# A change to a kernel

A Trainium2 kernel in raw Bass. Each change is traced through the code before it is run; then its result is given, and at the end why.

## The inputs

From the reference program:

~~~python
D_MODEL = 2048
BATCH = 1
SEQ = 256
DEPTH = 2
CHUNK = 64
EPS = 1e-6
M_HEADS = 8
M_DV = D_MODEL // 2 // M_HEADS
M_DK = M_DV // 2
M_CONV = 4
G_HEADS = 4
G_DV = D_MODEL // 2 // G_HEADS
G_DK = G_DV // 2
G_RANK = 16
G_TAU = 16.0
S5_GROUP = 16
S5_GROUPS = D_MODEL // S5_GROUP
S5_STATE = 64
D_FF = ((8 * D_MODEL) // 3 + 127) // 128 * 128
FFN_CONV = 3
M_QK = M_HEADS * M_DK
M_V = M_HEADS * M_DV
G_QK = G_HEADS * G_DK
G_V = G_HEADS * G_DV
SPLITS = (M_QK, M_QK, M_V, M_V, M_HEADS, M_HEADS, G_QK, G_QK, G_V, G_V, G_RANK)
SPLIT_IDX = tuple(np.cumsum(SPLITS)[:-1].tolist())
IN_WIDTH = sum(SPLITS)
MIX_WIDTH = M_V + G_V
N_EVEN = (DEPTH + 1) // 2
N_ODD = DEPTH // 2
kernel_name = "hybrid_mlstm_gla_s5_streaming_encoder"
~~~

The reference program's inputs, by name, type and shape:

~~~text
x: float32 [1, 256, 2048]
norm_mix: float32 [2, 2048]
norm_ffn: float32 [2, 2048]
ffn_w_up: float32 [2, 2048, 11008]
ffn_conv_w: float32 [2, 3, 11008]
ffn_conv_b: float32 [2, 11008]
ffn_w_down: float32 [2, 5504, 2048]
norm_final: float32 [2048]
w_in: float32 [1, 2048, 6176]
m_conv_w: float32 [1, 4, 1024]
m_conv_b: float32 [1, 1024]
m_b_igate: float32 [1, 8]
m_b_fgate: float32 [1, 8]
m_head_norm: float32 [1, 1024]
g_w_gate: float32 [1, 16, 512]
g_b_gate: float32 [1, 512]
g_head_norm: float32 [1, 1024]
w_out: float32 [1, 2048, 2048]
s5_lambda_re: float32 [1, 128, 64]
s5_lambda_im: float32 [1, 128, 64]
s5_log_dt: float32 [1, 128]
s5_b_re: float32 [1, 128, 64, 16]
s5_b_im: float32 [1, 128, 64, 16]
s5_c_re: float32 [1, 128, 16, 64]
s5_c_im: float32 [1, 128, 16, 64]
s5_d: float32 [1, 2048]
s5_w_glu: float32 [1, 2048, 2048]
s5_b_glu: float32 [1, 2048]
~~~

## The kernel

This version passes the check below. Parts that the changes do not touch are left out, as marked.

~~~python
import math
from contextlib import ExitStack, contextmanager
import concourse.bass as bass
from concourse import mybir
P = 128
D = 2048
L = 256
KT = D // P
FF = ((8 * D) // 3 + P - 1) // P * P
FT = FF // P
EPS = 1e-6
M_HEADS, M_DV, M_DK = 8, 128, 64
G_HEADS, G_DV, G_DK, G_RANK, G_TAU = 4, 256, 128, 16, 16.0
HEADS = M_HEADS + G_HEADS
S5_P, S5_N = 16, 64
S5_G = D // S5_P
PAIRS = S5_G // 2
# ... lines 18 to 23 stand in the diff
LEAD = 2
DOWN_BLOCKS = [8, 7, 7, 7, 7, 7]
ROT_FREE = 19
IN_TILES = 49
B_IN, B_OUT = 0, 2 * IN_TILES
B_UP0 = B_OUT + 2 * KT
B_DN0 = B_UP0 + 4 * FT
B_GLU = B_DN0 + 6 * KT
B_UP1 = B_GLU + 2 * KT
B_DN1 = B_UP1 + 4 * FT
# ... lines 34 to 37 left out
Q_DN0 = Q_UP0 + 2 * FT
Q_GLU = Q_DN0 + KT
# ... lines 40 to 42 left out
N_GLU = N_UP0 + 2 * FT
N_UP1 = N_GLU + KT
COLS = {}
# ... lines 46 to 54 left out
class Chain:
    def __init__(self, eng, sem):
        self.eng, self.sem, self.n, self.off = eng, sem, 0, 0
# ... lines 58 to 62 left out
    def loop(self, start, end, per):
        n0 = self.n
        with self.eng.Fori(start, end) as i:
            self.off = per * (i - start)
            yield i
            assert self.n - n0 == per, f"{self.n - n0} steps in the body"
        self.n, self.off = n0 + per * (end - start), 0
def hybrid_encoder(nc, t, out):
    f32, f32r, i32, u32 = mybir.dt.float32, mybir.dt.float32r, mybir.dt.int32, mybir.dt.uint32
    ACT, ALU = mybir.ActivationFunctionType, mybir.AluOpType
    V, A, G, TE = nc.vector, nc.scalar, nc.gpsimd, nc.tensor
    MUL, ADD, SUB, MAX, MIN = ALU.mult, ALU.add, ALU.subtract, ALU.max, ALU.min
    ctx = ExitStack()
    with ctx:
        def sem(name):
            return ctx.enter_context(nc.semaphore(name))
        def sb(name, shape, dt=f32):
            return ctx.enter_context(nc.sbuf_tensor(name, shape, dt))
        s5_p = nc.dram_tensor("s5_p", [KT, P, 2 * 4 * S5_N], f32, kind="Internal").ap()
        s5_c = nc.dram_tensor("s5_c", [KT, P, 2 * 4 * T5 * S5_P], f32, kind="Internal").ap()
# ... lines 83 to 89 stand in the diff
        lo = sb("lo", [P, RING, BW], f32r)
        with ExitStack() as phase:
            def ph(name, shape, dt=f32):
                return phase.enter_context(nc.sbuf_tensor(name, shape, dt))
            bc_in = ph("bc_in", [P, 2, 2, 4, 2, S5_P])
            pt = ph("pt", [P, 2, 4, 2, T5 * S5_P])
            cp = ph("cp", [P, 2, 2, 4, T5 * S5_P])
            bbar = ph("bbar", [P, 2, 4, 2, S5_P])
            k_win = ph("k_win", [P, T5, S5_P, T5])
            pow_in = ph("pow_in", [P, PAIRS, T5, 2])
            us = ph("us", [P, T5, KT, C5])
        xx = sb("xx", [P, KT, 2, L], f32r)
        xh, xl = xx[:, :, 0, :], xx[:, :, 1, :]
        par = sb("par", [P, NCOLS])
        ident = sb("ident", [P, P])
# ... lines 105 to 111 left out
        th = sb("th", [P, 2, L])
        lowt = sb("lowt", [P, 2, L])
        sumt = sb("sumt", [P, 2, L])
        tab = sb("tab", [P, 3, 2 * L])
        cgv = sb("cgv", [P, 2, L])
        cg, cv = cgv[:, 0, :], cgv[:, 1, :]
# ... lines 118 to 124 left out
        hb_glu = sb("hb_glu", [P, KT])
        with ExitStack() as phase:
            gqk = ph("gqk", [P, 2 * G_HEADS, L])
            mqk = ph("mqk", [P, 8, L])
            vals = ph("vals", [P, 2, KT * P])
            gates = ph("gates", [P, KT, L])
            nt = ph("nt", [P, KT, L])
            decay = ph("decay", [P, G_HEADS, L])
            xk = ph("xk", [P, 2, G_HEADS, L])
            at = ph("at", [P, G_HEADS, 3, P])
            masks = ph("masks", [P, 7, P])
            a_t = ph("a_t", [P, 2, M_HEADS])
        with ExitStack() as phase:
            aa = ph("aa", [P, FT, 2, L], f32r)
            ah, al = aa[:, :, 0, :], aa[:, :, 1, :]
        with ExitStack() as phase:
            pad = ph("pad", [P, ROT_FREE, 2, L])
            rot_c = ph("rot_c", [P, PAIRS, C5])
# ... lines 143 to 154 stand in the diff
        pb = psum[2:8]
        def col(name, j=0, n=P):
            return par[0:n, COLS[name] + j:COLS[name] + j + 1]
        ones_l = ones[:, 0:1].broadcast_to([P, L])
# ... lines 159 to 163 left out
        pt_t = ut[:, 0, 0:2, :].rearrange("p a b -> p (a b)")
        bd = th[:, :, :].rearrange("p a b -> p (a b)").rearrange("p (s m d c) -> p s m d c", s=2, m=4, d=2)
        bb = lowt[:, 0, :].rearrange("p (x m c) -> p x m c", x=4, m=4)
        pq_pt = sumt[:, :, :].rearrange("p a (m c r) -> p a m c r", m=4, r=T5)
# ... lines 168 to 173 left out
        ych = uu
        turned_back = [x.rearrange("p a b -> p (a b)").rearrange("p (a z m c) -> p a z m c", a=2, z=2, m=4)
                       for x in (ut[:, 0, :, :], tab[:, 1:3, :])]
        xo = ut[:, 1, :, :].rearrange("p a b -> p (a b)").rearrange("p (s z m c) -> p s z m c", s=2, z=2, m=4)
        by_cos = (cgv[:, :, :].rearrange("p a (m c) -> p a m c", m=4),
                  tab[:, 0, :].rearrange("p (a m c) -> p a m c", a=2, m=4))
        by_sin = [acc[o][:, :].rearrange("p (a m c) -> p a m c", a=2, m=4) for o in range(2)]
# ... lines 181 to 188 stand in the diff
        zv_all = nt[:, 9:16, :].rearrange("p a b -> p (a b)").rearrange("p (n v m) -> p n v m", v=2, m=PAIRS)
        zv = lambda n: zv_all[:, n - 6, :, :]
        MAGIC = 1.5 * 2.0 ** 23
        params_in, gate_in, s5_in = sem("params_in"), sem("gate_in"), sem("s5_in")
# ... lines 193 to 195 left out
        hi_done, lo_done, block_used = sem("hi_done"), sem("lo_done"), sem("block_used")
        tile_read = sem("tile_read")
        low_done, conv_new = sem("low_done"), sem("conv_new")
        gate_new, glu_new = sem("gate_new"), sem("glu_new")
# ... lines 200 to 203 left out
        tanh_done = sem("tanh_done")
# ... lines 205 to 211 left out
        s5_dma_p, s5_dma_t = sem("s5_dma_p"), sem("s5_dma_t")
        s5_dma_c = [sem("s5_dma_c0"), sem("s5_dma_c1")]
# ... lines 214 to 224 left out
        us_new, u_out, uk_new = sem("us_new"), sem("u_out"), sem("uk_new")
        u_in = [sem(f"u_in{x}") for x in range(KT // 2)]
        p_full, c_full, t_full, rot_full = ([sem(f"{x}_full{s}") for s in range(SLOTS)] for x in ("p", "c", "t", "rot"))
        x_zero = sem("x_zero")
# ... lines 229 to 235 stand in the diff
        def act_split(a, b0, n, i, js):
            for j in js:
                s, first, per = place(b0, n, j)
                a.wait_ge(raw_full[s], 16 * first + 16 * per * i)
                if b0 + j >= RING or not isinstance(i, int):
                    a.wait_ge(block_used, b0 + j - RING + 1 + n * i)
                A.activation(hi[:, s, :], raw[:, s, :], ACT.Copy).then_inc(hi_done, 1)
        def dve_split(v, b0, n, i, js):
            for j in js:
                s, _, _ = place(b0, n, j)
                v.wait_ge(hi_done, b0 + j + 1 + n * i)
                V.tensor_tensor(lo[:, s, :], raw[:, s, :], hi[:, s, :].bitcast(f32),
                                SUB).then_inc(lo_done, 1)
        def pe_tile(p, b0, n, i, j0, q, q_i, blocks, x2, ready):
            bank = acc[q % 2]
            if q >= 2:
                p.wait_ge(tile_read, q - 1 + q_i)
            k, total = 0, sum(blocks)
            for m, nk in enumerate(blocks):
                s, _, _ = place(b0, n, j0 + m)
                p.wait_ge(lo_done, b0 + j0 + m + 1 + n * i)
                ready(k + nk)
                for x in range(nk):
                    w = slice(x * P, x * P + P)
                    if k == 0:
                        TE.matmul(bank[:, :], hi[:, s, w], x2[:, k, :, :], start=True, stop=False)
                        last = TE.matmul(bank[:, L:], lo[:, s, w], x2[:, k, 0, :], start=False, stop=False)
                    else:
                        TE.matmul(bank[:, L:], lo[:, s, w], x2[:, k, 0, :], start=False, stop=False)
                        last = TE.matmul(bank[:, :], hi[:, s, w], x2[:, k, :, :], start=False,
                                         stop=k == total - 1)
                    k += 1
                last.then_inc(block_used, 1)
        def low_half(a, q, used, **kw):
            a.wait_ge(block_used, used)
            A.activation(lowt[:, q % 2, :], acc[q % 2][:, L:], ACT.Copy, **kw).then_inc(low_done, 1)
        def joined(v, q, low):
            v.wait_ge(low_done, low)
            return V.tensor_tensor(sumt[:, q % 2, :], acc[q % 2][:, 0:L], lowt[:, q % 2, :], ADD)
        def pool_squares(g, chain, n, q0, new=tile_read):
            g.wait_ge(new, q0 + 1)
            chain(G.tensor_tensor(ssq[:, :], h[:, 0, :], h[:, 0, :], MUL))
            for i in range(1, KT - 1):
                g.wait_ge(new, q0 + 1 + i)
                chain(G.tensor_tensor(sqt[:, :], h[:, i, :], h[:, i, :], MUL))
                chain(G.tensor_tensor(ssq[:, :], ssq[:, :], sqt[:, :], ADD))
            g.wait_ge(new, q0 + KT)
# ... lines 283 to 285 left out
        def pe_norm(p, n):
            p.wait_ge(ssq_ready, n - 1)
            TE.matmul(pb[5][:, 0:L], ones[:, :], ssq[:, :], start=True, stop=True).then_inc(norm_sum, 1)
        def act_norm(a, n):
            a.wait_ge(norm_sum, n)
            A.activation(sqt_root[:, :], pb[5][:, 0:L], ACT.Sqrt, bias=col("eps"),
                         scale=1.0 / D).then_inc(norm_root, 1)
# ... lines 293 to 295 left out
        def dve_scaled(v, n, gain):
            for q in range(4):
                if q >= 2:
                    v.wait_ge(xl_new, 4 * (n - 1) + q - 1)
                for k in range(4 * q, 4 * q + 4):
                    last = V.scalar_tensor_tensor(ut[:, q % 2, k % 4, :], h[:, k, :], col(gain, k),
                                                  rstd[:, :], MUL, MUL)
                last.then_inc(u_new, 1)
# ... lines 304 to 306 left out
        def dve_low(v, n, q):
            v.wait_ge(xh_new, 4 * (n - 1) + q + 1)
            V.tensor_tensor(xl[:, 4 * q:4 * q + 4, :], ut[:, q % 2, :, :],
                            xh[:, 4 * q:4 * q + 4, :].bitcast(f32), SUB).then_inc(xl_new, 1)
        def act_high(a, n):
            for q in range(4):
                a.wait_ge(u_new, 4 * (n - 1) + q + 1)
                A.activation(xh[:, 4 * q:4 * q + 4, :], ut[:, q % 2, :, :], ACT.Copy).then_inc(xh_new, 1)
        block = ctx.enter_context(nc.Block())
        @block.sync
        def _(sp):
            sp.dma_start(lam[:, :, :], t["lam"]).then_inc(s5_in, 16)
            for q in range(4):
                sp.dma_start(h[:, 4 * q:4 * q + 4, :], t["x"][:, 4 * q:4 * q + 4, :]).then_inc(x_in[q], 16)
            sp.dma_start(par[:, :], t["par"]).then_inc(params_in, 16)
            sp.dma_start(wg, t["g_w_gate"]).then_inc(gate_in, 16)
            def fetch(b0, n, i, j, src, width):
                s, _, _ = place(b0, n, j)
                if b0 + j >= RING or not isinstance(i, int):
                    sp.wait_ge(lo_done, b0 + j - RING + 1 + n * i)
                sp.dma_start(raw[:, s, 0:width], src).then_inc(raw_full[s], 16)
# ... lines 328 to 348 left out
            def load_bc(i, s):
                kt = 2 * i + s
                if isinstance(i, int):
                    sp.wait_ge(x_free, 1)
                else:
                    sp.wait_ge(s5_kt_new, kt - 1)
                    sp.wait_ge(s5_pt_new, kt - 1)
                for part, name in enumerate(("s5_b", "s5_c")):
                    sp.dma_start(bc_in[:, s, part, :, :, :].rearrange("p m a n -> p (m a n)"),
                                 t[name][:, bass.ds(kt * 4 * 2 * S5_P, 4 * 2 * S5_P)]).then_inc(bc_full[s], 16)
# ... lines 359 to 361 left out
            fetch_columns("w_out", B_OUT, 2 * KT)
            fetch_columns("up0", B_UP0, 4 * FT)
            fetch_down("down0", B_DN0, before=load_bc, start=1)
# ... lines 365 to 378 stand in the diff
            def load_rot(kt):
                s = kt % SLOTS
                if kt >= SLOTS:
                    sp.wait_ge(xo_new, kt - SLOTS + 1)
                sp.dma_start(rot[:, s, :, :, :].rearrange("p a m c -> p a (m c)"),
                             s5_rot[kt, :, :, :]).then_inc(rot_full[s], 16)
            def load_t(kt):
                s = kt % SLOTS
                sp.wait_ge(s5_dma_t, 16 * (kt + 1))
                if kt >= SLOTS:
                    sp.wait_ge(y_done, kt - SLOTS + 1)
                sp.dma_start(t_op[:, s, :, :], s5_t[kt, :, :].rearrange("(m x) (j n) -> (x j) m n", m=4, j=T5)
                             ).then_inc(t_full[s], 16)
            def load_c(kt):
                s = kt % SLOTS
                sp.wait_ge(s5_dma_c[kt % 2], 16 * (kt // 2 + 1))
# ... lines 395 to 442 stand in the diff
            fetch_columns("up1", B_UP1, 4 * FT)
            fetch_down("down1", B_DN1)
            for q in range(4):
                sp.wait_ge(fin_new, q + 1)
                sp.dma_start(out[:, 4 * q:4 * q + 4, :], fin[:, 4 * q:4 * q + 4, :]).then_inc(out_sem, 16)
            sp.wait_ge(out_sem, 64)
        @block.gpsimd
        def _(g):
            chain = Chain(g, pool_chain)
            chain(G.memset(ident[:, :], 0.0))
            chain(G.affine_select(out=ident[:, :], in_=ident[:, :], compare_op=ALU.not_equal, fill=1.0,
# ... lines 454 to 586 left out
            for i in range(KT):
                g.wait_ge(tile_read, Q_OUT + 1 + i)
# ... lines 589 to 607 left out
            g.wait_ge(block_used, B_DN0)
# ... lines 609 to 612 left out
            g.wait_ge(al_new, FT)
# ... lines 614 to 643 left out
            def tile_squares(kt):
                g.wait_ge(tile_read, Q_DN0 + 1 + kt)
# ... lines 646 to 651 left out
                else:
                    chain(ins)
            for kt in range(KT):
                input_powers(kt)
# ... lines 656 to 662 stand in the diff
                w = turned_back[o]
                g.wait_ge(q_new, kt + 1)
                if kt >= 2:
                    g.wait_ge(xo_new, kt - 1)
                for a in range(2):
                    ins = G.tensor_tensor(w[:, a, :, :, 1:], qq[:, o, :, :, 0:C5 - 1],
                                          rot[:, s, a, :, 0:C5 - 1].unsqueeze(1).broadcast_to([P, 2, 4, C5 - 1]), MUL)
# ... lines 670 to 672 left out
                G.tensor_tensor(xo[:, o, 0, :, 1:], w[:, 0, 0, :, 1:], w[:, 1, 1, :, 1:], SUB)
                G.tensor_tensor(xo[:, o, 1, :, 1:], w[:, 0, 1, :, 1:], w[:, 1, 0, :, 1:], ADD).then_inc(xo_new, 1)
            pool_squares(g, chain, 4, 0, glu_new)
            pool_squares(g, chain, 5, Q_DN1)
        @block.scalar
        def _(a):
            chain = Chain(a, act_chain)
            for q in range(4):
# ... lines 681 to 683 left out
                A.activation(ut[:, q % 2, :, :], h[:, 4 * q:4 * q + 4, :], ACT.Square).then_inc(sq_new, 1)
# ... lines 685 to 693 left out
            A.activation(rows[:, 2, :], rows[:, 2, :], ACT.Ln, bias=col("one", n=M_HEADS)).then_inc(ln_done, 1)
            with a.Fori(0, 4) as i:
                for m in range(2):
                    act_split(a, B_IN + 4, 4, i, range(2 * m, 2 * m + 2))
                    low_half(a, 1 + m, B_IN + 4 + 2 * m + 4 * i,
                             scale=par[:, bass.ds(COLS["gqk_scale"] + 2 * i + m, 1)])
            def tanh_of_conv(i, m):
                a.wait_ge(conv_new, 1 + m + 2 * i)
                A.activation(th[:, m, :], cg[:, :], ACT.Tanh, scale=0.5).then_inc(tanh_done, 1)
# ... lines 703 to 716 left out
            A.activation(exp_m, rows[:, 4, :], ACT.Exp, scale=-1.0).then_inc(em_new, 1)
            for i in range(8):
                act_split(a, B_IN + 36, 4, i, range(2))
                a.wait_ge(gla_x, i + 1)
                A.activation(xk[:, i % 2, :, :], xk[:, i % 2, :, :], ACT.Exp,
                             scale=1.0 / G_TAU).then_inc(gla_e, 1)
                act_split(a, B_IN + 36, 4, i, range(2, 4))
                if i % 2 == 1:
                    g = i // 2
                    a.wait_ge(block_used, B_IN + 34 + V_BLOCKS * (g + 1))
                    A.activation(vals[:, 1, 4 * P * g:4 * P * (g + 1)], (pb[5] if g % 2 == 0 else acc[1])[:, :],
                                 ACT.Copy).then_inc(v_copied, 1)
            def numerators(m):
# ... lines 730 to 732 left out
                if m < M_HEADS:
                    A.activation(nt[:, m, :], pb[4][:, 0:L], ACT.Copy)
                    A.activation(sq[:, 0:L], pb[4][:, 0:L], ACT.Square).then_inc(num_read, 1)
                else:
                    x = 2 * m - M_HEADS
                    A.activation(nt[:, x:x + 2, :], pb[4][:, :].rearrange("p (a b) -> p a b", a=2), ACT.Copy)
                    A.activation(sq, pb[4][:, :], ACT.Square).then_inc(num_read, 1)
            for k in range(16):
# ... lines 741 to 752 left out
                A.activation(th[:, k % 2, :], sumt[:, (17 + k) % 2, :], ACT.Tanh,
                             scale=0.5).then_inc(tanh_done, 1)
            numerators(HEADS - 1)
            a.wait_ge(dd_new, 1)
            A.activation(rss, rss, ACT.Sqrt, bias=col("eps", n=HEADS),
                         scale=col("inv_dv", n=HEADS)).then_inc(root_rows, 1)
            for k in range(KT):
                a.wait_ge(mix_new, k + 1)
                A.activation(xh[:, k, :], ut[:, 0, k % 4, :], ACT.Copy).then_inc(mixh_new, 1)
            with a.Fori(0, KT // 2) as i:
                act_split(a, B_OUT + LEAD, 4, i, range(4))
            def ffn(b_up, b_dn, q_up, n, layer):
                act_norm(a, n)
                act_high(a, 2 + layer)
                def high(i):
                    a.wait_ge(a_new, layer * FT + i + 1)
                    A.activation(ah[:, bass.ds(i, 1), :], th[:, 1:2, :], ACT.Copy).then_inc(ah_new, 1)
                def up_pair(i, first):
# ... lines 771 to 775 left out
                    a.wait_ge(conv_new, 8 + 2 * layer * FT + 1 + 2 * i)
                    A.activation(th[:, 0, :], cg[:, :], ACT.Tanh, scale=0.5).then_inc(tanh_done, 1)
# ... lines 778 to 795 left out
                if layer == 0:
# ... lines 797 to 804 left out
                    A.activation(sqt_root[:, 0:C5], pb[5][:, 0:C5], ACT.Sqrt, bias=col("eps"),
                                 scale=1.0 / D).then_inc(norm_root, 1)
# ... lines 807 to 812 left out
            def store_c(i, s):
                kt = 2 * i + s
                a.wait_ge(s5_kt_new, kt + 1)
                a.dma_start(s5_c[kt, :, :], cp[:, s, :, :, :].rearrange("p a m n -> p (a m n)")
                            ).then_inc(s5_dma_c[s], 16)
            def gained(i, s):
                kt = 2 * i + s
                a.wait_ge(tile_read, Q_DN0 + 1 + kt)
                A.activation(us[:, :, bass.ds(kt, 1), :].squeeze(2),
                             h[:, bass.ds(kt, 1), :].squeeze(1).rearrange("p (c j) -> p j c", j=T5), ACT.Copy,
                             scale=par[:, bass.ds(COLS["g_mix1"] + kt, 1)]).then_inc(us_new, 1)
            def store_u(i):
                a.wait_ge(us_new, 2 * i + 2)
                if not (isinstance(i, int) and i == 0):
                    a.wait_ge(u_out, 16 * i)
                a.dma_start(u_dram[i, :, :].rearrange("p (j n) -> p j n", j=T5),
                            us[:, :, bass.ds(2 * i, 2), :].rearrange("p j k c -> p j (k c)")).then_inc(u_out, 16)
            def diagonal(i, s):
# ... lines 831 to 834 left out
                for two in range(2):
                    r = slice(S5_N * two, S5_N * (two + 1))
                    ins = A.activation(bd[r, s, :, :, S5_P * two:S5_P * (two + 1)], bbar[r, s, :, :, :], ACT.Copy)
                ins.then_inc(s5_bd_new, 1)
            def store_p_t(i, s):
# ... lines 840 to 854 stand in the diff
                first = isinstance(i, int)
                last_kt = (i, 0) if m else (i - 1, 1)
                if not (first and m == 0):
                    gained(*last_kt)
                diagonal(i, m)
                act_split(a, B_DN0 + LEAD, 12, i, range(6 * m + 2, 6 * m + 4))
# ... lines 861 to 864 left out
                act_split(a, B_DN0 + LEAD, 12, i, range(6 * m + 4, 6 * m + 6))
# ... lines 866 to 868 left out
            def steps_of(kt):
                if kt >= 2:
                    a.wait_ge(q_new, kt - 1)
                A.activation(rdat[:, kt % 2, :, 1:], r_step[:, 4 * kt:4 * kt + 4].unsqueeze(2).broadcast_to(
                    [P, 4, C5 - 1]), ACT.Copy).then_inc(r_new, 1)
            def gelu(x):
                a.wait_ge(y_done, 2 * x + 2)
# ... lines 876 to 884 stand in the diff
            for kt in range(KT + 2):
                if kt + 2 < KT:
                    steps_of(kt + 2)
                if kt >= 3 and kt % 2 == 1:
                    gelu((kt - 3) // 2)
# ... lines 890 to 903 stand in the diff
        def _(v):
            chain = Chain(v, dve_chain)
            LN2 = (0.693359375, -2.12194440e-4)
# ... lines 907 to 909 left out
            chain(V.tensor_scalar(z(1), z(1), MAGIC, None, SUB))
            for part in LN2:
                chain(V.scalar_tensor_tensor(z(0), z(1), -part, z(0), MUL, ADD))
# ... lines 913 to 928 left out
            v.wait_ge(block_used, 2)
            V.tensor_scalar(rows[:, 0, :], acc[0][0:8, 0:L], col("b_i", n=8), None, ADD)
            V.tensor_scalar(rows[:, 1, :], acc[0][32:40, 0:L], col("b_f", n=8), None, ADD)
            V.tensor_scalar(glr, acc[0][64:80, 0:L], 1.0, None, MUL).then_inc(tile_read, 1)
# ... lines 933 to 939 left out
            with v.Fori(0, 4) as i:
                for m in range(2):
                    dve_split(v, B_IN + 4, 4, i, range(2 * m, 2 * m + 2))
                    v.wait_ge(low_done, 1 + m + 2 * i)
                    V.scalar_tensor_tensor(gqk[:, 2 * i + m, :], acc[(1 + m) % 2][:, 0:L],
                                           par[:, bass.ds(COLS["gqk_scale"] + 2 * i + m, 1)],
                                           lowt[:, (1 + m) % 2, :], MUL, ADD).then_inc(tile_read, 1)
# ... lines 947 to 958 left out
            def conv(q, low, used, o, base, taps):
                joined(v, q, low).then_inc(tile_read, 1)
                v.wait_ge(tile_read, used)
# ... lines 962 to 971 left out
            def silu(i, m):
                v.wait_ge(tanh_done, 1 + m + 2 * i)
# ... lines 974 to 1135 left out
            def output_products(i, s, part):
                kt = 2 * i + s
                cr, ci = bc_in[:, s, 1, :, 0, :], bc_in[:, s, 1, :, 1, :]
                for d, (x, y) in enumerate(((cr, 2 * part), (ci, 1 - part))):
                    last = V.tensor_tensor(
                        pq_cp[:, d], x.unsqueeze(3).broadcast_to([P, 4, S5_P, T5]),
                        powers[:, bass.ds(4 * kt, 4), 0:T5, y].unsqueeze(2).broadcast_to([P, 4, S5_P, T5]), MUL)
                last.then_inc(s5_cq_new, 1)
# ... lines 1144 to 1146 left out
            def down_and_form(i, s):
# ... lines 1148 to 1151 left out
                if not first:
                    v.wait_ge(s5_kt_turned, kt - 1)
                    v.wait_ge(s5_dma_c[s], 16 * i)
# ... lines 1155 to 1167 left out
            v.wait_ge(block_used, B_GLU)
            V.tensor_scalar(hb_glu[:, :], par[:, COLS["b_glu"]:COLS["b_glu"] + KT], 0.5, None, MUL)
            V.memset(lowt[:, :, :].rearrange("p s (m c) -> p (s m) c", c=C5)[:, :, 0], 0.0).then_inc(x_zero, 1)
# ... lines 1171 to 1178 left out
            def rotate_in(kt):
                s, o = kt % SLOTS, kt % 2
                v.wait_ge(x_done, kt + 1)
                v.wait_ge(rot_full[s], 16 * (kt // SLOTS) + 16)
# ... lines 1183 to 1188 left out
            def turned(kt):
# ... lines 1190 to 1192 left out
                V.tensor_tensor(by_sin[o][:, 0], by_cos[o][:, 1], by_sin[o][:, 0], SUB).then_inc(in_new, 1)
            def scan(kt):
# ... lines 1195 to 1197 left out
                if kt >= 2:
                    v.wait_ge(xo_new, kt - 1)
                for part in range(2):
                    ins = V.tensor_tensor_scan(qq[:, o, part, :, :].rearrange("p m c -> p (m c)"),
# ... lines 1202 to 1210 stand in the diff
            for kt in range(KT):
                if kt < KT:
                    turned(kt)
                if kt + 1 < KT:
                    rotate_in(kt + 1)
                if kt < KT:
                    scan(kt)
                if kt in (0, 3, 6):
                    scaled(kt // 3 + 1, 0, 4)
# ... lines 1220 to 1237 stand in the diff
                for k in range(4 * q, 4 * q + 4):
                    ins = V.scalar_tensor_tensor(fin[:, k, :], h[:, k, :], col("g_final", k), rstd[:, :], MUL, MUL)
                ins.then_inc(fin_new, 1)
        @block.tensor
        def _(p):
            p.wait_ge(consts_ready, 1)
            for q in range(4):
                p.wait_ge(sq_new, q + 1)
                for k in range(4):
                    last = TE.matmul(pb[5][:, 0:L], ones[:, :], ut[:, q % 2, k, :], start=q == 0 and k == 0,
                                     stop=q == 3 and k == 3)
                last.then_inc(sq_used if q < 3 else norm_sum, 1)
            def u_ready(n):
                return lambda k: p.wait_ge(xl_new, 4 * (n - 1) + -(-k // 4))
            always = lambda k: None
            two = [BT, BT]
            for j in range(2):
                p.wait_ge(lo_done, j + 1)
                u_ready(1)(BT * j + BT)
                for x in range(BT):
                    k, w = BT * j + x, slice(x * P, x * P + P)
                    TE.matmul(acc[0][:, 0:L], hi[:, j, w], xx[:, k, 0, :], start=k == 0, stop=False)
                    TE.matmul(acc[0][:, 0:L], hi[:, j, w], xx[:, k, 1, :], start=False, stop=False)
                    last = TE.matmul(acc[0][:, 0:L], lo[:, j, w], xx[:, k, 0, :], start=False, stop=k == KT - 1)
                last.then_inc(block_used, 1)
            p.wait_ge(gate_in, 16)
            p.wait_ge(tile_read, 1)
            for x in range(G_HEADS):
# ... lines 1266 to 1273 stand in the diff
            def value_blocks(g, js):
                banks = pb[4:6] if g % 2 == 0 else acc
                if js[0] == 0:
                    if g == 1:
                        p.wait_ge(tile_read, 17)
# ... lines 1279 to 1281 left out
                for j in js:
                    b = B_IN + 34 + V_BLOCKS * g + j
                    s, _, _ = place(b, 4, 0)
                    p.wait_ge(lo_done, b + 1)
                    for x in range(2):
                        k, w = 2 * j + x, slice(x * 4 * P, (x + 1) * 4 * P)
                        for half in range(2):
# ... lines 1289 to 1291 left out
                            last = TE.matmul(banks[half][:, :], xl[:, k, r], hi[:, s, w], start=False,
                                             stop=k == KT - 1)
                    last.then_inc(block_used, 1)
            p.wait_ge(rows_new, 1)
            for half in range(2):
                last = TE.transpose(pb[3][:, half * M_HEADS:(half + 1) * M_HEADS],
                                    rows[:, 3, half * P:(half + 1) * P], ident[0:M_HEADS, 0:M_HEADS])
            last.then_inc(a_turned, 1)
            def gla_level(m):
# ... lines 1301 to 1307 left out
                for x in range(G_HEADS):
                    if m == 0:
                        last = TE.matmul(pb[0][:, x * P:(x + 1) * P], xk[:, 0, x, 0:P], xk[:, 0, x, P:L],
                                         start=True, stop=True)
                        continue
                    for c in range(2):
                        w = slice(c * P, (c + 1) * P)
                        lhs, rhs = (xk[:, s, x, w], xk[:, s, x, w]) if m < 8 else (gqk[:, 4 + x, w], gqk[:, x, w])
                        last = TE.matmul(pb[2 * s + x // 2][:, (x % 2 * 2 + c) * P:(x % 2 * 2 + c + 1) * P],
                                         lhs, rhs, start=True, stop=True)
                last.then_inc(gla_mm, 1)
# ... lines 1319 to 1337 left out
            def squares(m):
                p.wait_ge(num_read, m + 1)
                for e in range(1 if m < M_HEADS else 2):
                    last = TE.matmul(pb[5][0:HEADS, L:], select(m), sq[:, e * L:(e + 1) * L], start=False,
                                     stop=m == HEADS - 1 and e == 1, skip_group_check=True)
                last.then_inc(rows_done, 1)
# ... lines 1344 to 1359 left out
            def gla_head(m):
                squares(M_HEADS + m - 1)
                for e in range(2):
# ... lines 1363 to 1365 left out
                    last = TE.matmul(pb[4][:, e * L + P:(e + 1) * L], vals[:, 1, vs], at[:, m, 2, :],
                                     start=False, stop=True, skip_group_check=True)
                last.then_inc(num_done, 1)
# ... lines 1369 to 1388 left out
            pairs_of_tiles(B_OUT, Q_OUT, KT // 2, xx, lambda k: p.wait_ge(mixl_new, k))
            def ffn(b_up, b_dn, q_up, q_dn, n, layer):
                pe_norm(p, n)
                pairs_of_tiles(b_up, q_up, FT, xx, u_ready(2 + layer))
                def down(i, m):
                    pe_tile(p, b_dn, 12, i, 6 * m, q_dn + m, 2 * i, DOWN_BLOCKS, aa,
                            lambda k: p.wait_ge(al_new, layer * FT + k))
# ... lines 1396 to 1407 left out
            halves = [slice(S5_N * two, S5_N * (two + 1)) for two in range(2)]
            def kt_turn(i, s, wait):
# ... lines 1410 to 1415 left out
                for m in range(4):
                    for part in range(2):
                        TE.matmul(pb[2][32 * m:32 * m + 32, 0:T5 * S5_P], bd[:, s, m, part, :],
# ... lines 1419 to 1430 stand in the diff
            for j in range(T5):
                last = TE.matmul(pb[5][:, 0:C5], steps[:, j, :, :, :].rearrange("p w q r -> p (w q r)"),
                                 ssq[:, :].rearrange("p (c j) -> p j c", j=T5)[:, j], start=j == 0, stop=j == T5 - 1)
            last.then_inc(norm_sum, 1)
            def chunk_states(kt):
                s = kt % SLOTS
                p.wait_ge(p_full[s], 16 * (kt // SLOTS) + 16)
# ... lines 1438 to 1440 left out
                for part in range(2):
                    for m in range(4):
                        for r in halves:
                            last = TE.matmul(states[(kt + 1) % 3][r, part * L + m * C5:part * L + (m + 1) * C5],
                                             p_op[r, s, 4 * part + m, :], uu[r, kt // 4, m, kt % 4, :],
                                             start=True, stop=True)
                last.then_inc(x_done, 1)
            def chunk_outputs(kt):
                s, o, bank = kt % SLOTS, kt % 2, pb[kt // 2 % 2]
                p.wait_ge(t_full[s], 16 * (kt // SLOTS) + 16)
                if o == 0 and kt >= 4:
                    p.wait_ge(yg_pair, kt // 2 - 1)
                cols = [slice(m * 2 * C5 + o * C5, m * 2 * C5 + (o + 1) * C5) for m in range(4)]
                for m in range(4):
                    for r in halves:
                        TE.matmul(bank[r, cols[m]], t_op[r, s, m, :], uu[r, kt // 4, m, kt % 4, :],
                                  start=o == 0 and m == 0, stop=False, skip_group_check=True)
                p.wait_ge(c_full[s], 16 * (kt // SLOTS) + 16)
                p.wait_ge(xo_new, kt + 1)
                for m in range(4):
                    for part in range(2):
                        for r in halves:
                            last = TE.matmul(bank[r, cols[m]], c_op[r, s, 4 * part + m, :], xo[r, o, part, m, :],
                                             start=False, stop=part == 1, skip_group_check=True)
                last.then_inc(y_done, 1)
            chunk_states(0)
# ... lines 1467 to 1478 stand in the diff
    import numpy as np
    k, n = w.shape
    w = w.reshape(k // (BT * P), BT, P, columns, P).transpose(3, 0, 2, 1, 4)
    return np.ascontiguousarray(w).reshape(columns * (k // (BT * P)), P, BW)
# ... lines 1483 to 1485 left out
def lay_out(inp):
# ... lines 1487 to 1494 left out
    gate = np.zeros((D, P), z)
# ... lines 1496 to 1553 left out
~~~

## The check

Each version is built for the chip and then run in the instruction-level simulator with its race detector on. The run must end, and the outputs must be finite and agree with the reference within bounds. A version can fail by a data race, a semaphore race, a deadlock, NaN or inf, wrong values, a read of memory that it has not written, or a refusal by the build. The simulator fills memory that was never written with NaN and refuses most reads of bytes that still belong to an earlier tile. The race detector takes semaphore waits and drains, with what follows from them, as order. Queue order serves between TensorE's matmuls and transposes, except in the row-tile case below; on another engine it does not order a compute instruction's write after an earlier compute instruction's read, whatever the distance. It also counts as data races, when nothing orders them, two engines on one PSUM bank and 32-partition quadrant, reads included; two matmuls from different row tiles of one tiling mode into one bank and quadrant; and two Pool instructions in which different Q7 cores both read or both write the same 16 partitions, the cores being counted from each operand's start partition. A wait on an engine's compute instruction covers its earlier compute instructions. Most reads of SBUF or PSUM bytes last written under another tensor's name are refused, padding included.

## Change 1, to the kernel above

~~~diff
--- before.py
+++ after.py
@@ -18,6 +18,7 @@
 T5 = 4
 C5 = L // T5
 SLOTS = 4
+Y_PARTS = [(0, 4), (4, 8), (8, 12), (12, 14), (14, 16)]
 BT = 8
 BW = BT * P
 RING = 4
@@ -83,7 +84,6 @@
         s5_t = nc.dram_tensor("s5_t", [KT, P, T5 * S5_P * T5], f32, kind="Internal").ap()
         s5_rot = nc.dram_tensor("s5_rot", [KT, P, 2, 4 * C5], f32, kind="Internal").ap()
         u_dram = nc.dram_tensor("u_dram", [KT // 2, P, T5 * 2 * C5], f32, kind="Internal").ap()
-        y_dram = nc.dram_tensor("y_dram", [4, 4, P, 4 * C5], f32, kind="Internal").ap()
         h = sb("h", [P, KT, L])
         raw = sb("raw", [P, RING, BW])
         hi = sb("hi", [P, RING, BW], f32r)
@@ -143,12 +143,12 @@
             rot_s = ph("rot_s", [P, PAIRS, C5])
             rot_t = ph("rot_t", [P, 2, PAIRS * C5 // 2])
         with ExitStack() as phase:
+            p_op = ph("p_op", [P, SLOTS, 4 * 2, S5_N])
+            rot = ph("rot", [P, SLOTS, 2, 4, C5])
+            t_op = ph("t_op", [P, SLOTS, 4, T5 * S5_P])
+            c_op = ph("c_op", [P, SLOTS, 2 * 4, T5 * S5_P])
             uu = ph("uu", [P, 4, 4, 4, C5])
             yg = ph("yg", [P, 4, 4, 4, C5])
-            p_op = ph("p_op", [P, SLOTS, 4 * 2, S5_N])
-            c_op = ph("c_op", [P, SLOTS, 2 * 4, T5 * S5_P])
-            t_op = ph("t_op", [P, SLOTS, 4, T5 * S5_P])
-            rot = ph("rot", [P, SLOTS, 2, 4, C5])
             qq = ph("qq", [P, 2, 2, 4, C5])
         psum = [ctx.enter_context(nc.psum_tensor(f"bank{i}", [P, 512], f32)) for i in range(8)]
         acc = psum[0:2]
@@ -181,8 +181,8 @@
         rdat = lowt[:, :, :].rearrange("p s (m c) -> p s m c", m=4)
         states = pb[2:5]
         rr5 = rstd[:, 0:C5]
-        def tiles(x, q):
-            return x[:, 4 * q:4 * q + 4, :].rearrange("p k (j c) -> p j k c", j=T5)
+        def tiles(x, k0, k1):
+            return x[:, k0:k1, :].rearrange("p k (j c) -> p j k c", j=T5)
         z5 = nt[:, 2:8, :].rearrange("p a b -> p (a b)").rearrange("p (n m) -> p n m", m=PAIRS)
         z = lambda n: z5[:, n, :]
         lam = nt[:, 8, 0:3 * PAIRS].rearrange("p (a m) -> p a m", a=3)
@@ -229,7 +229,7 @@
         x_done, x_read, in_new = sem("x_done"), sem("x_read"), sem("in_new")
         r_new, q_new, xo_new = sem("r_new"), sem("q_new"), sem("xo_new")
         y_done, yg_pair = sem("y_done"), sem("yg_pair")
-        ys_out, ys_in = ([sem(f"{x}{q}") for q in range(4)] for x in ("ys_out", "ys_in"))
+        ys_in = [sem(f"ys_in{x}") for x in range(len(Y_PARTS))]
         glh_new, gll_new = sem("glh_new"), sem("gll_new")
         def place(b0, n, j):
             return (b0 + j) % RING, (b0 + j) // RING + 1, n // RING
@@ -365,14 +365,13 @@
             w = t["glu"]
             for j in range(2):
                 fetch(B_GLU, 4, 0, j, w[j, :, :], BW)
-            sp.wait_ge(block_used, B_GLU)
             def load_u(x):
                 sp.wait_ge(u_out, 16 * (x + 1))
                 sp.dma_start(uu[:, x // 2, :, x % 2 * 2:x % 2 * 2 + 2, :].rearrange("p m k c -> p m (k c)"),
                              u_dram[x, :, :].rearrange("(m x) (j n) -> (x j) m n", m=4, j=T5)).then_inc(u_in[x], 16)
             def load_p(kt):
                 s = kt % SLOTS
-                sp.wait_ge(s5_dma_p, 16 * (kt + 1))
+                sp.wait_ge(s5_dma_p, 32 * (kt + 1))
                 if kt >= SLOTS:
                     sp.wait_ge(x_done, kt - SLOTS + 1)
                 sp.dma_start(p_op[:, s, :, :].rearrange("p x n -> p (x n)"), s5_p[kt, :, :]).then_inc(p_full[s], 16)
@@ -395,48 +394,42 @@
                 if kt >= SLOTS:
                     sp.wait_ge(y_done, kt - SLOTS + 1)
                 sp.dma_start(c_op[:, s, :, :].rearrange("p x n -> p (x n)"), s5_c[kt, :, :]).then_inc(c_full[s], 16)
-            def store_y(q):
-                sp.wait_ge(yg_pair, 2 * q + 2)
-                sp.dma_start(y_dram[q, :, :, :].rearrange("m x n -> x m n"),
-                             yg[:, q, :, :, :].rearrange("p m k c -> p m (k c)")).then_inc(ys_out[q], 16)
-            def load_y(q):
-                sp.wait_ge(ys_out[q], 16)
-                sp.dma_start(ych[:, q, :, :, :].rearrange("p j k c -> p (j k c)"),
-                             y_dram[q, :, :, :].rearrange("m (x j) n -> (m x) (j n)", j=T5)).then_inc(ys_in[q], 16)
-            load_p(0)
-            load_u(0)
-            load_rot(0)
-            load_p(1)
-            load_u(1)
-            load_rot(1)
-            for kt in range(2):
+            def move_y(x):
+                k0, k1 = Y_PARTS[x]
+                sp.wait_ge(yg_pair, k1 // 2)
+                for m in range(4):
+                    sp.dma_start(ych[2 * S5_P * m:2 * S5_P * (m + 1), k0 // 4, :, k0 % 4:k0 % 4 + k1 - k0, :]
+                                 .rearrange("p j k c -> p j (k c)"),
+                                 yg[:, k0 // 4, m, k0 % 4:k0 % 4 + k1 - k0, :].rearrange("p k c -> p (k c)")
+                                 ).then_inc(ys_in[x], 16)
+            def freed(groups):
+                sp.wait_ge(block_used, B_GLU - len(DOWN_BLOCKS) + groups)
+            freed(1)
+            for kt in range(SLOTS):
+                load_p(kt)
+                load_rot(kt)
+            freed(2)
+            for kt in range(SLOTS):
                 load_t(kt)
                 load_c(kt)
-                load_p(kt + 2)
-                load_u(kt + 2)
-                load_rot(kt + 2)
-            for kt in range(2, SLOTS):
-                load_t(kt)
-                load_c(kt)
-                load_u(kt + 2)
+            freed(3)
+            for x in range(KT // 2):
+                load_u(x)
+            for kt in range(SLOTS, SLOTS + 3):
+                load_p(kt)
             for kt in range(SLOTS, KT):
-                load_p(kt)
+                if kt + 3 < KT:
+                    load_p(kt + 3)
                 load_rot(kt)
-                if kt < SLOTS + 2:
-                    load_u(kt + 2)
                 load_t(kt)
                 load_c(kt)
                 if kt == 8:
                     for j in range(2, 4):
                         fetch(B_GLU, 4, 0, j, w[j, :, :], BW)
-                if kt >= 11 and kt % 4 == 3:
-                    store_y((kt - 11) // 4)
-                if kt >= 12 and kt % 4 == 0:
-                    load_y((kt - 12) // 4)
-            load_y(1)
-            for q in range(2, 4):
-                store_y(q)
-                load_y(q)
+                if kt in (8, 12):
+                    move_y(kt // 4 - 2)
+            for x in range(2, len(Y_PARTS)):
+                move_y(x)
             with sp.Fori(1, KT // 2) as i:
                 for j in range(4):
                     fetch(B_GLU, 4, i, j, w[4 * i + j, :, :], BW)
@@ -656,7 +649,7 @@
                 if kt >= 1:
                     tile_squares(kt - 1)
             tile_squares(KT - 1)
-            g.wait_ge(s5_dma_p, 16 * KT)
+            g.wait_ge(s5_dma_p, 32 * KT)
             chain(G.memset(xo.rearrange("p s z m c -> p (s z m) c")[:, :, 0], 0.0))
             for kt in range(KT):
                 s, o = kt % SLOTS, kt % 2
@@ -840,15 +833,20 @@
                 kt = 2 * i + s
                 a.wait_ge(s5_kt_turned, kt + 1)
                 if not (isinstance(i, int) and kt == 0):
-                    a.wait_ge(s5_dma_p, 16 * kt)
+                    a.wait_ge(s5_dma_p, 32 * kt)
                     a.wait_ge(s5_dma_t, 16 * kt)
-                A.activation(pt_t, pb[0][:, :], ACT.Copy)
+                A.activation(pt_t.rearrange("p (w m n) -> p m w n", w=2, m=4),
+                             pb[0][:, :].rearrange("p (m w n) -> p m w n", m=4, w=2), ACT.Copy)
                 k = pb[2][:, 0:S5_P * T5].rearrange("p (c r) -> p c r", r=T5)
                 for j in range(T5):
                     ins = A.activation(k_win[:, j, :, j:T5], k[:, :, 0:T5 - j], ACT.Copy)
                 ins.then_inc(s5_p_out, 1)
                 a.wait_ge(s5_p_out, kt + 1)
-                a.dma_start(s5_p[kt, :, :], pt_t).then_inc(s5_dma_p, 16)
+                half = 4 * S5_N
+                for part in range(2):
+                    a.dma_start(s5_p[kt, :, half * part:half * (part + 1)].rearrange("(w x) n -> x w n", w=2),
+                                pt_t[S5_N * part:S5_N * (part + 1), :].rearrange("x (w n) -> x w n", w=2)
+                                ).then_inc(s5_dma_p, 16)
                 a.dma_start(s5_t[kt, :, :], k_win[:, :, :, :].rearrange("p j c r -> p (j c r)")).then_inc(s5_dma_t, 16)
             def down_and_store(i, m):
                 act_split(a, B_DN0 + LEAD, 12, i, range(6 * m, 6 * m + 2))
@@ -876,9 +874,15 @@
                 A.activation(yg[:, x // 2, :, x % 2 * 2:x % 2 * 2 + 2, :],
                              pb[x % 2][:, :].rearrange("p (m k c) -> p m k c", m=4, k=2),
                              ACT.Gelu_apprx_tanh).then_inc(yg_pair, 1)
-            def gelu_high(q):
-                a.wait_ge(ys_in[q], 16)
-                A.activation(tiles(xh, q), ych[:, q, :, :, :], ACT.Copy).then_inc(glh_new, 1)
+            def gelu_high(x):
+                k0, k1 = Y_PARTS[x]
+                a.wait_ge(ys_in[x], 64)
+                A.activation(tiles(xh, k0, k1), ych[:, k0 // 4, :, k0 % 4:k0 % 4 + k1 - k0, :], ACT.Copy).then_inc(glh_new, 1)
+            def gate(i, m):
+                low_half(a, Q_GLU + m, B_GLU + 2 * m + 2 + 8 * i)
+                a.wait_ge(tile_read, Q_GLU + 1 + m + 4 * i)
+                A.activation(th[:, m % 2, :], sumt[:, (Q_GLU + m) % 2, :], ACT.Tanh, scale=0.5,
+                             bias=hb_glu[:, bass.ds(4 * i + m, 1)]).then_inc(tanh_done, 1)
             a.wait_ge(x_zero, 1)
             steps_of(0)
             steps_of(1)
@@ -890,14 +894,17 @@
                 if kt in (10, 14):
                     gelu_high((kt - 10) // 4)
             gelu_high(2)
+            act_split(a, B_GLU + LEAD, 8, 0, range(0, 2))
             gelu_high(3)
-            with a.Fori(0, KT // 4) as i:
+            gelu_high(4)
+            gate(0, 0)
+            for m in range(1, 4):
+                act_split(a, B_GLU + LEAD, 8, 0, range(2 * m, 2 * m + 2))
+                gate(0, m)
+            with a.Fori(1, KT // 4) as i:
                 for m in range(4):
                     act_split(a, B_GLU + LEAD, 8, i, range(2 * m, 2 * m + 2))
-                    low_half(a, Q_GLU + m, B_GLU + 2 * m + 2 + 8 * i)
-                    a.wait_ge(tile_read, Q_GLU + 1 + m + 4 * i)
-                    A.activation(th[:, m % 2, :], sumt[:, (Q_GLU + m) % 2, :], ACT.Tanh, scale=0.5,
-                                 bias=hb_glu[:, bass.ds(4 * i + m, 1)]).then_inc(tanh_done, 1)
+                    gate(i, m)
             ffn(B_UP1, B_DN1, Q_UP1, 4, 1)
             act_norm(a, 5)
         @block.vector
@@ -1202,9 +1209,20 @@
                                                rdat[:, o, :, :].rearrange("p m c -> p (m c)"),
                                                by_sin[o][:, 1 - part].rearrange("p m c -> p (m c)"), 0.0, MUL, ADD)
                 ins.then_inc(q_new, 1)
-            def gelu_low(q):
-                v.wait_ge(glh_new, q + 1)
-                V.tensor_tensor(tiles(xl, q), ych[:, q, :, :, :], tiles(xh, q).bitcast(f32), SUB).then_inc(gll_new, 1)
+            def gelu_low(x):
+                k0, k1 = Y_PARTS[x]
+                v.wait_ge(glh_new, x + 1)
+                V.tensor_tensor(tiles(xl, k0, k1), ych[:, k0 // 4, :, k0 % 4:k0 % 4 + k1 - k0, :],
+                                tiles(xh, k0, k1).bitcast(f32), SUB).then_inc(gll_new, 1)
+            def gated(i, m):
+                joined(v, Q_GLU + m, N_GLU + 1 + m + 4 * i).then_inc(tile_read, 1)
+                v.wait_ge(tanh_done, 24 + FT + 1 + m + 4 * i)
+                chain(V.scalar_tensor_tensor(cg[:, :].rearrange("p (j c) -> p j c", j=T5),
+                                             th[:, m % 2, :].rearrange("p (j c) -> p j c", j=T5), 1.0,
+                                             ych[:, bass.ds(i, 1), :, m, :].squeeze(1), ADD, MUL))
+                hv = h[:, bass.ds(4 * i + m, 1), :].squeeze(1).rearrange("p (c j) -> p j c", j=T5)
+                V.scalar_tensor_tensor(hv, cg[:, :].rearrange("p (j c) -> p j c", j=T5), 0.5, hv,
+                                       MUL, ADD).then_inc(glu_new, 1)
             scaled(0, 0, 2)
             scaled(0, 2, 4)
             rotate_in(0)
@@ -1220,18 +1238,17 @@
                 if kt in (11, 15):
                     gelu_low((kt - 11) // 4)
             gelu_low(2)
+            dve_split(v, B_GLU + LEAD, 8, 0, range(0, 2))
             gelu_low(3)
-            with chain.loop(0, KT // 4, 4) as i:
+            gelu_low(4)
+            gated(0, 0)
+            for m in range(1, 4):
+                dve_split(v, B_GLU + LEAD, 8, 0, range(2 * m, 2 * m + 2))
+                gated(0, m)
+            with chain.loop(1, KT // 4, 4) as i:
                 for m in range(4):
                     dve_split(v, B_GLU + LEAD, 8, i, range(2 * m, 2 * m + 2))
-                    joined(v, Q_GLU + m, N_GLU + 1 + m + 4 * i).then_inc(tile_read, 1)
-                    v.wait_ge(tanh_done, 24 + FT + 1 + m + 4 * i)
-                    chain(V.scalar_tensor_tensor(cg[:, :].rearrange("p (j c) -> p j c", j=T5),
-                                                 th[:, m % 2, :].rearrange("p (j c) -> p j c", j=T5), 1.0,
-                                                 ych[:, bass.ds(i, 1), :, m, :].squeeze(1), ADD, MUL))
-                    hv = h[:, bass.ds(4 * i + m, 1), :].squeeze(1).rearrange("p (c j) -> p j c", j=T5)
-                    V.scalar_tensor_tensor(hv, cg[:, :].rearrange("p (j c) -> p j c", j=T5), 0.5, hv,
-                                           MUL, ADD).then_inc(glu_new, 1)
+                    gated(i, m)
             ffn(B_UP1, B_DN1, Q_UP1, Q_DN1, 4, 1, "g_ffn1")
             dve_norm(v, chain, 5)
             for q in range(4):
@@ -1266,8 +1283,8 @@
                 last = TE.matmul(pb[x // 2][:, (x % 2) * L:(x % 2) * L + L], wg[:, x * P:(x + 1) * P], glr,
                                  start=True, stop=True)
             last.then_inc(z_done, 1)
-            def pairs_of_tiles(b0, q0, n, x2, ready):
-                with p.Fori(0, n) as i:
+            def pairs_of_tiles(b0, q0, n, x2, ready, start=0):
+                with p.Fori(start, n) as i:
                     for m in range(2):
                         pe_tile(p, b0, 4, i, 2 * m, q0 + m, 2 * i, two, x2, ready)
             pairs_of_tiles(B_IN + 2, 1, 8, xx, always)
@@ -1419,12 +1436,9 @@
                                   cp[:, s, part, m, :], start=part == 0, stop=False, skip_group_check=True)
                 TE.matmul(pb[2][:, 0:S5_P * T5].rearrange("p (c r) -> p c r", r=T5)[:, :, 0], ident[:, :],
                           skip[:, bass.ds(kt, 1), :].squeeze(1), start=False, stop=True, skip_group_check=True)
-                for part in range(2):
-                    for m in range(4):
-                        for r in halves:
-                            x = (4 * part + m) * S5_N
-                            last = TE.matmul(pb[0][r, x:x + S5_N], pt[r, s, m, part, :], ident[r, r],
-                                             start=True, stop=True)
+                for m in range(4):
+                    last = TE.transpose(pb[0][:, m * P:(m + 1) * P], pt[:, s, m, :, :].rearrange("p a n -> p (a n)"),
+                                        ident[:, :])
                 last.then_inc(s5_kt_turned, 1)
             ffn(B_UP0, B_DN0, Q_UP0, Q_DN0, 2, 0)
             p.wait_ge(ssq_ready, 2)
@@ -1467,12 +1481,35 @@
             chunk_states(1)
             p.wait_ge(s5_p_out, KT)
             chunk_states(2)
-            for kt in range(3, KT + 3):
+            for kt in range(3, KT + 2):
                 if kt < KT:
                     chunk_states(kt)
                 chunk_outputs(kt - 3)
+            def glu_part(m, k0, k1):
+                bank = acc[(Q_GLU + m) % 2]
+                for k in range(k0, k1):
+                    s, _, _ = place(B_GLU, 4, 2 * m + k // BT)
+                    w = slice(k % BT * P, k % BT * P + P)
+                    if k % BT == 0:
+                        p.wait_ge(lo_done, B_GLU + 2 * m + k // BT + 1)
+                    for x, (k_first, _) in enumerate(Y_PARTS):
+                        if k == k_first:
+                            p.wait_ge(gll_new, x + 1)
+                    if k == 0:
+                        TE.matmul(bank[:, :], hi[:, s, w], xx[:, k, :, :], start=True, stop=False)
+                        last = TE.matmul(bank[:, L:], lo[:, s, w], xx[:, k, 0, :], start=False, stop=False)
+                    else:
+                        TE.matmul(bank[:, L:], lo[:, s, w], xx[:, k, 0, :], start=False, stop=False)
+                        last = TE.matmul(bank[:, :], hi[:, s, w], xx[:, k, :, :], start=False, stop=k == KT - 1)
+                return last
             p.wait_ge(q_new, KT)
-            pairs_of_tiles(B_GLU, Q_GLU, KT // 2, xx, lambda k: p.wait_ge(gll_new, -(-k // 4)))
+            glu_part(0, 0, 8).then_inc(block_used, 1)
+            chunk_outputs(KT - 1)
+            glu_part(0, 8, 12)
+            glu_part(1, 0, 12)
+            glu_part(0, 12, KT).then_inc(block_used, 1)
+            glu_part(1, 12, KT).then_inc(block_used, 2)
+            pairs_of_tiles(B_GLU, Q_GLU, KT // 2, xx, always, start=1)
             ffn(B_UP1, B_DN1, Q_UP1, Q_DN1, 4, 1)
             pe_norm(p, 5)
 def _blocks(w, columns):
~~~

### Trace

1. Inventory, in diff order.
- `Y_PARTS` has five tile ranges, and `y_dram` goes.
- The phase tensors are reordered: `p_op, rot, t_op, c_op, uu, yg, qq`.
- `tiles` takes k0,k1. `ys_in` has 5 semaphores and `ys_out` goes.
- Sync: `wait_ge(block_used, B_GLU)` is removed, `freed(1..3)` added, `s5_dma_p` counts 32 per tile, `move_y` replaces store/load, and the loads are reordered.
- Pool waits `32 * KT`.
- ACT: `store_p_t` changes layout and uses two DMAs; `gelu_high` is by part; `gate` is peeled for i=0.
- DVE: `gelu_low` and `gated` are likewise peeled, and `chain.loop` starts at 1.
- PE: `pairs_of_tiles` gets `start`, four transposes into `pb[0]` replace 16 matmuls, and `glu_part` is interleaved around `chunk_outputs(KT-1)`.

2. Early loads over `aa`. FT=43, one k of `aa` is 2*256*4 = 2048 B. `p_op` is 8192, `rot` 8192 (end 16384), `t_op` 4096, `c_op` 8192 (end 28672), `uu` 16384 (end 45056), `yg` ends 61440, `qq` ends 65536. The down groups end at k=8, 15, 22: bytes 16384, 30720, 45056. `freed(1)` waits B_GLU-5, which is group 1 of the last tile. So `p_op`/`rot` are free, `t_op`/`c_op` fit under 30720, and `uu` ends exactly at 45056. The 65536 end is below the 88064 of `aa`. `yg` and `qq` are written only after chunk outputs or states, later in PE order than all down matmuls.

3. Does `load_rot` at `freed(1)` outrun the writer of `s5_rot`? The tables sit in bytes 38912 to 88064, which `aa` covers from k=19. The last down tile needs `al_new` of every k, so the tables were given up before then. The table store's own wait is left out; the block wait still comes after all of `aa` is written.

4. P layout. Old: `pb[0][64w+x, (4a+m)*64+n]` = pt[64w+n, m, a, x]. New transpose: row 64a+x, column 128m+64w+n holds the same value. The ACT copy puts it at `pt_t[64a+x, 256w+64m+n]`. The DMA for part a writes row 64w+x, column 256a+64m+n, the old place. The fp32 transpose with `ident` is [128,128] into 128 columns of PSUM, all fp32, and nothing accumulates, so bits cleared in the bank do no harm. It reads all 128 partitions of `pt`, as the two halves did.

5. `s5_dma_p`: two DMAs give 32. `a.wait_ge(s5_dma_p, 32 * kt)` precedes the next copy, so only one tile is in flight and each multiple of 32 means landed. `load_p(0)` waits 32, Pool waits 512. The DMAs wait `s5_p_out` kt+1 for the copied bytes.

6. `move_y`. Source partition 4x+j of block m goes to partition 32m+x, slot j; the flat orders of [128, n] and [32, 4, n] agree with the old `"m (x j) n -> (m x) (j n)"`. The source steps partitions in dim 0 only, as does the destination. The shapes differ in rank but not in count (32*4*256 = 128*256; half that for parts 3 and 4). The Trainium skill speaks of the two patterns' slowest dims separately and does not demand equal shapes; a builder check on this cannot be seen.

7. Does `ych` (=`uu`) overwrite inputs still being read? Part 0 waits `yg_pair` 2, so `y_done` 4: tiles 0..3 are finished with. Part 3 waits 7, so `y_done` 14: it writes q=3, k 0..1, tiles 12 and 13 only. Part 4 waits 8, `y_done` 16. Each part overwrites its own tiles, whose states ran before their outputs. `ys_in` gets 4*16 = 64, the value `gelu_high` waits.

8. Sync progress. `load_u(7)` needs `store_u(7)`, which depends on down tiles only. `load_p(4..6)` need `x_done` 1..3, and states(2) needs its own inputs and `s5_p_out` KT. In the loop at kt=4: `load_p(7)` needs `x_done` 4, `load_rot(4)` `xo_new` 1, `load_t(4)` `y_done` 1. States(3) then outputs(0) satisfy them with loaded slots. At kt=12: `load_p(15)` needs `x_done` 12, `load_t(12)` `y_done` 9; `move_y(1)` needs `yg_pair` 4. At kt=15, `y_done` 12 suffices. No entry waits on something behind it.

9. PE tail. The loop 3..17 runs outputs 0..14, leaving `y_done` 15. `glu_part(0, 0, 8)` waits `gll_new` 1 and 2. ACT's `gelu_high(1)` is at kt=14, before `gelu(7)` at kt=17, which needs `y_done` 16. DVE's `gelu_low(1)` is at kt=15, after scan(15). So PE reaches `chunk_outputs(15)`, then `gelu(7)` runs, `move_y(4)` follows, and `gelu_high(2)` feeds `glu_part(0, 8, 12)`. No cycle.

10. `glu_part(1, 0, 12)` needs `lo_done` B_GLU+3 and +4. ACT splits blocks 2 and 3 after `gelu_high(2)`, waiting `block_used` B_GLU-1 and B_GLU. DVE splits after `gelu_low(2)`. Both precede parts 3 and 4. Raw blocks 2,3 are fetched at kt=8. Satisfied.

11. `block_used`: +1 after block 0's k 0..7, +1 after block 1, +2 after tile 1, reaching B_GLU+4. Split j=2 waits B_GLU+1, j=3 +2, j=4 +3, j=5 +4; j=6 waits +5 from tile 2. The slots released match. `gate(0,0)` waits +2, `gate(0,1)` +4. Is an increment of 2 legal on a matmul? The Trainium skill gives 1 as the compute step, which leaves some doubt, though no printed check refuses it. One engine posts all increments, so no wait has two possible sources.

12. Accumulator banks. `by_sin` lives in `acc`; `p.wait_ge(q_new, KT)` precedes the first GLU matmul. Tile 0 and tile 1 use different banks, each opened once with start=True. `chunk_outputs(15)` writes `pb[1]`, a different bank, so the open group in `acc` keeps its bits. Tile 2 (i=1) waits `tile_read` Q_GLU+1, which covers tile 0's join.

13. Peeled gates. `tanh_done`, `tile_read`, `low_done` and `glu_new` counts follow from i=0. `chain` takes 4 steps before the loop, and 4 per trip inside with start=1. `th[:, m % 2]` is rewritten only after the later join, which is behind its reader. `lowt` (`rdat`) is rewritten after `block_used` B_GLU+2, behind PE's `q_new` wait. In `gated(0, m)` the DVE reads `ych` q=0 after `glh_new` and `ys_in`.

14. Forecast: a pass. The riskiest access is the DMA into `uu` during the last down tile and again under `ych`. It is closed by `freed(3)`, byte 45056, and by `sp.wait_ge(yg_pair, k1 // 2)`. What remains is a builder refusal of unequal DMA shapes or the increment of 2.

Verdict before the run: it passes the check (chance of passing: 80 in 100).

### Result

The version failed with a data race.

~~~text
RaceCondition: Single-core race (core 0)
WRITE(xx) without proper synchronization with prior op READ(k_win) that updates s5_dma_t to 256, but this WRITE only waited on s5_dma_t >= 240. The prior op is SDMA packets on HWDGE queue of Activation (qActDynamicHW) engines 0,1,2,3,4,5,6,7,8,9,10,11,12,13,14,15 (#73 on engine 0).
Prior Instruction I-3183 : ACT DMACopy out=[dt.float32@s5_t_set+491520:[[256, 128], [1, 256]]] in=[dt.float32@k_win_set:[[256, 128], [1, 256]]] queue=qActDynamicHW mode=Copy oob_is_err=True cce_op=AluOpType.bypass single_packet=False ant_dge_precooked=True  update:S[s5_dma_t]+=16
Current Instruction I-5098 : DVE TensorTensor wait:S[glh_new]>=2 out=[dt.float32r@xx_set+2304:[[8192, 128], [64, 4], [512, 4], [1, 64]]] in=[dt.float32@uu_set+1024:[[4096, 128], [1, 1024]], dt.float32@xx_set+2048:[[8192, 128], [64, 4], [512, 4], [1, 64]]] op=AluOpType.subtract  update:S[gll_new]++1
~~~

## Trying a fix

`gelu_low(1)` on DVE writes `xl` of tiles 4 to 7. Tile 5's `xl` is bytes 11264 to 12288 of `xx`, exactly where `k_win` lay. The ACT queue's `s5_t[15]` store reads it and takes `s5_dma_t` to 256; the DVE is known to be past 240 only. Before the change, sync passed `load_t(15)`, which waits 256, before `load_y(1)`. Now `move_y(1)` runs at kt=12, after waits of 208 on `s5_dma_t`, 112 and 96 on `s5_dma_c`. Tile 4 likewise covers `cp` slot 1, read by the last `s5_c` store. A repair has to put these totals before the part's `ys_in`. `move_y` is the one place that orders both `gelu_high` and `gelu_low` and leaves the early move.

~~~diff
--- before.py
+++ after.py
@@ -398,4 +398,7 @@
                 k0, k1 = Y_PARTS[x]
                 sp.wait_ge(yg_pair, k1 // 2)
+                sp.wait_ge(s5_dma_t, 16 * KT)
+                for done in s5_dma_c:
+                    sp.wait_ge(done, 16 * (KT // 2))
                 for m in range(4):
                     sp.dma_start(ych[2 * S5_P * m:2 * S5_P * (m + 1), k0 // 4, :, k0 % 4:k0 % 4 + k1 - k0, :]
~~~

Sync now sees `s5_dma_t` 256 and both `s5_dma_c` at 128 before it issues a part, and `ys_in`, `glh_new` and the DVE's wait carry that on. The totals are the ones `load_t(15)` and `load_c(14)`, `load_c(15)` wait for. ACT likely issues every store before its first `yg_pair`, so no cycle should arise. What remains is a second fault that this one hid, such as the increment of 2 or another early overlap in later parts. Chance of passing: 77 in 100.

The patched version passed the check.

The run confirms that the patch removes the reported race and that no cycle arises; the patched version was not run on a chip. It supplies the missing order: `gelu_high` through `ys_in`, and `gelu_low` through `glh_new`, now stand behind the final counts. The two `s5_dma_c` waits were not tested alone. That ACT issues every store before its first `yg_pair` was a guess at left-out lines. Two sentences of the try are false: that a repair has to put the totals before the part's `ys_in`, and that `move_y` is the one place that orders both. ACT could wait after `ys_in` and before `gelu_high`, and `glh_new` carries that on to `gelu_low`. Part 0 also waits for the last `k_win` store, which its tiles do not touch.

## Why change 1 failed

Allocation decides the case: a tensor allocated after a phase closes takes over its bytes, so a write to `xx` must be ordered after the reads by the stores that still use the phase's tensors. A wait for a store's full semaphore count gives that order. The passing kernel had that order only as a side effect of its queue position, through a load wait meant for another tensor.

On a chip this is unclear. The Trainium skill's DMA page says a later descriptor's completion on one engine's queue implies that earlier ones have finished reading. `store_u(7)` (`u_out` 128) would give that only if it were issued after the last `s5_t` store, and its call site is left out.

The trace in hindsight. No step visited the reuse of `xx` over the first phase. Step 7 asked only whether `ych` is overwritten early, and step 13 followed `ych`, `th` and `lowt`. The destinations `tiles(xh, k0, k1)` and `tiles(xl, k0, k1)` were taken as free.

Step 8 placed `move_y(1)` at kt=12 but tested only for deadlock. It did not list the waits for tiles 13 to 15 that used to stand before `load_y(1)`. The printed allocation order, the sizes and `sp.wait_ge(s5_dma_t, 16 * (kt + 1))` were enough to find the gap.

Step 14 named `uu` as the riskiest access, which was the wrong buffer, and its list of what remained left this overlap out, so its forecast of a pass was false.

The same check on `cp` (bytes 6144 to 10240, tiles 3 and 4) finds printed `load_c` waits of only 80 on `s5_dma_c[0]` before `move_y(0)`, against 128. The kernel before the change had printed `load_c` waits of only 112 there before `load_y(0)`, and it passed. So that shortfall is not new, and whether a left-out line orders the pair is open. The patched version waits for 128 on both.

To carry over. When a DMA or load is moved earlier in a queue, list the completion waits that it used to stand behind. Then check every buffer written downstream of it, with its byte range, against every access to an earlier phase's tensors there that may still be under way.
